# A change to a kernel

A Trainium2 kernel in raw Bass for eight cores. Each change is traced through the code before it is run; then its result is given, and at the end why.

## The inputs

From the reference program:

~~~python
D_MODEL = 1024
BATCH = 32
SEQ = 2048
DEPTH = 2
N_MIXERS = 2
N_MEM = 256
HG_HEADS = 8
HG_DK = D_MODEL // HG_HEADS
HG_DV = D_MODEL // HG_HEADS
D_MIX = HG_HEADS * HG_DV
HG_CHUNK = 16
CONV_WIDTH = 3
XA_HEADS = 4
XA_DH = 128
D_XA = XA_HEADS * XA_DH
D_IN = 4 * D_MIX + D_XA
D_CAT = D_MIX + D_XA
N_HGRN = (DEPTH + 1) // 2
N_CONV = DEPTH // 2
DN_ALPHA = (2 * DEPTH) ** 0.25
DN_BETA = (8 * DEPTH) ** -0.25
LN_EPS = 1e-5
RMS_EPS = 1e-5
kernel_name = "hgrn2_shortconv_memxattn_deepnorm_hybrid"
def setup_inputs(seed: int = 0) -> dict:
    key = jax.random.key(seed)
    ks = jax.random.split(key, 14)
    f32 = jnp.float32
    x = jax.random.normal(ks[0], (BATCH, SEQ, D_MODEL), f32)
    mem = jax.random.normal(ks[1], (BATCH, N_MEM, D_MODEL), f32)
    w_in = jax.random.normal(ks[2], (DEPTH, D_MODEL, D_IN), f32) * D_MODEL ** -0.5
    w_out = jax.random.normal(ks[3], (DEPTH, D_CAT, D_MODEL), f32) * (D_CAT ** -0.5 * DN_BETA)
    ln_g = 1.0 + 0.02 * jax.random.normal(ks[4], (DEPTH, D_MODEL), f32)
    ln_b = 0.02 * jax.random.normal(ks[5], (DEPTH, D_MODEL), f32)
    hgrn_lb_logits = 0.1 * jax.random.normal(ks[6], (N_HGRN + 1, D_MIX), f32)
    hgrn_norm_w = 1.0 + 0.02 * jax.random.normal(ks[7], (N_HGRN, HG_DV), f32)
    conv_w = jax.random.normal(ks[8], (N_CONV, CONV_WIDTH, D_MIX), f32) * CONV_WIDTH ** -0.5
    mem_ln_g = 1.0 + 0.02 * jax.random.normal(ks[9], (D_MODEL,), f32)
    mem_ln_b = 0.02 * jax.random.normal(ks[10], (D_MODEL,), f32)
    w_mem_kv = jax.random.normal(ks[11], (D_MODEL, 2 * D_XA), f32) * D_MODEL ** -0.5
    return {"x": x, "mem": mem, "w_in": w_in, "w_out": w_out, "ln_g": ln_g, "ln_b": ln_b,
            "hgrn_lb_logits": hgrn_lb_logits, "hgrn_norm_w": hgrn_norm_w, "conv_w": conv_w,
            "mem_ln_g": mem_ln_g, "mem_ln_b": mem_ln_b, "w_mem_kv": w_mem_kv}
~~~

## The kernel

This version passes the check below. Parts that the changes do not touch are left out, as marked.

~~~python
import numpy as np
from contextlib import ExitStack
import concourse.bass as bass
import concourse.mybir as mybir
from concourse.bass_utils import run_bass_kernel_spmd
F32 = mybir.dt.float32
BF16 = mybir.dt.bfloat16
AF = mybir.ActivationFunctionType
ALU = mybir.AluOpType
D = 1024
DIN = 4608
NMEM = 256
ST = 512
ALPHA = 4.0 ** 0.25
LN_EPS = 1e-5
RMS_EPS = 1e-5
XA_SCALE = 128.0 ** -0.5
NCORES = 8
RING = "ABCD"
BANKS = RING + "EFGH"
NPARTS = 9
NRES = 3
KEYS_BY_DMA = 24
PROBS_BY_DMA = 24
ROWS_BY_DMA = 2
CASTING = 24
CAT_SLOTS = {"h": 12, "x0": 5, "c": 11, "x1": 5}
class Queue:
    def __init__(self, eng):
        self.eng = eng
        self.met = {}
    def wait_ge(self, sem, value):
        if value > self.met.get(sem.name, 0):
            self.eng.wait_ge(sem, value)
            self.met[sem.name] = value
class Fills:
    def __init__(self):
        self.count = {b: 0 for b in BANKS}
        self.number = {}
        self.bank = {}
        self.turn = 0
    def next(self, bank, name):
        if bank is None:
            bank = RING[self.turn % len(RING)]
            self.turn += 1
        self.bank[name] = bank
        self.number[name] = self.count[bank]
        self.count[bank] += 1
        return bank, self.number[name]
SEMS = (
    ["full_" + b for b in BANKS] + ["drained_" + b for b in BANKS]
    + ["consts", "eps", "mhalf", "ident", "fresh", "zero", "params", "affine", "lng0", "lng1", "lbl", "lbp", "convw", "normw", "lbsig"]
    + ["mem_in0", "mem_in1", "mstat", "mvar", "mlog", "mrstd", "mneg", "mnorm", "mscale", "mtb", "ktok", "xtb0", "xtb1"]
    + [f"stage{i}" for i in range(9)] + ["recast", "bounce0", "bounce1", "wo_back0", "wo_back1"] + [f"x_raw{c}" for c in range(8)] + ["x_first0", "x_first1"]
    + [f"{n}{i}" for n in ("part", "back") for i in range(NPARTS)] + [f"wo_load{i}" for i in range(4)]
    + [f"{n}{i}" for n in ("x_res", "stored") for i in range(NRES)] + ["x_in0", "x_in1"]
    + ["lf", "en", "ed", "dgx", "rs", "rsg", "sq", "scan", "rho", "dsub", "carry", "dgd", "rho0", "ktb", "qtb", "ub", "state",
       "halo_in", "halo_out", "cv0", "cv1", "cv2", "mgate", "conv",
       "xmax", "xrec", "xp", "xpt", "lnst", "lnag", "lneps", "lnlog", "lnrstd", "lnc", "lnout", "xbb"]
)
class Kernel:
    def __init__(self, nc, es, nseq, slen):
        self.nc, self.nseq, self.slen = nc, nseq, slen
        self.nsub = slen // ST
        self.nsb = nseq * self.nsub
        self.nunits = 8 * self.nsb
        self.nsteps = self.nunits + 18
        self.sem = {n: es.enter_context(nc.semaphore(n)) for n in SEMS}
        self.fills = Fills()
        self.part_no = {}
        self.read_no = {}
        self.tile_no = {}
        self.tile_of_step = {}
        self.mtiles = 2 * nseq
        self.groups = [(0, 1)] + [(a, min(a + 2, nseq)) for a in range(1, nseq, 2)]
        for s in range(self.nsteps):
            for part in self.parts(s):
                self.part_no[part] = len(self.part_no)
            if s == PROBS_BY_DMA:
                self.by_pe_count = len(self.read_no)
            if self.memory_read(s):
                self.read_no[self.memory_read(s)] = len(self.read_no)
            if self.out_tile(s):
                self.tile_of_step[s] = len(self.tile_no)
                self.tile_no[self.out_tile(s)] = len(self.tile_no)
        self.tiles = list(self.tile_no)
        self.heads_list = list(self.read_no)
        self.part_list = list(self.part_no)
        self.cast_list = []
        begins = {}
        for s in range(self.nsteps):
            begins[s] = len(self.cast_list)
            self.cast_list += self.unit_casts(s) + self.other_casts(s)
        self.cast_no = {part: f for f, part in enumerate(self.cast_list)}
        self.stage_of, self.stage_turn, self.stage_before = [], [], []
        last, turns = {}, {}
        for f in range(len(self.cast_list)):
            if f < begins[8]:
                t = (0, 1, 5, 6, 7, 2, 3, 4)[f % 8]
            elif f < begins[15]:
                t = (0, 5, 6, 7)[f % 4]
            elif f < begins[18]:
                t = (0, 5, 6, 7, 8)[f % 5]
            else:
                t = (0, 1, 7, 8)[f % 4]
            self.stage_of.append(t)
            self.stage_before.append(last.get(t))
            turns[t] = turns.get(t, 0) + 1
            self.stage_turn.append(turns[t])
            last[t] = f
        self.stage_last = last
        self.bounce_after = max(f for f in range(begins[8]) if self.stage_of[f] == 1) + 1
        self.loads_of, self.backs_of = {}, {}
        loads, backs = [0] * NPARTS, [0] * NPARTS
        for part, n in self.part_no.items():
            r = n % NPARTS
            if part not in self.cast_no:
                loads[r] += 1
                self.loads_of[part] = loads[r]
            elif self.goes_back(part):
                backs[r] += 1
                self.backs_of[part] = backs[r]
        self.wo_loads, self.wo_fresh = {}, {}
        loads, layer = 0, 0
        for l, sb, tt in self.tiles:
            if tt == 0:
                self.wo_fresh[l, sb] = l != layer
                loads, layer = loads + (l != layer), l
                self.wo_loads[l, sb] = loads
    def has_unit(self, u):
        return 0 <= u < self.nunits
    def memory_read(self, s):
        it, j = divmod(s, 8)
        l, sb, h = (1, it - 2, j) if j < 4 else (0, it, j - 4)
        return (l, sb, h) if 0 <= sb < self.nsb else None
    def out_tile(self, s):
        it, j = divmod(s, 8)
        l, sb, tt = (1, it - 3, j + 2) if j < 2 else (0, it - 1, j - 2) if j < 6 else (1, it - 2, j - 6)
        return (l, sb, tt) if 0 <= sb < self.nsb else None
    def is_short(self, s):
        return self.has_unit(s) and not self.out_tile(s)
    def memory_parts(self, s):
        if 2 <= s <= 5:
            return [("k", 0, s - 2), ("w", 0, s - 2)]
        if 11 <= s <= 14 and self.nseq > 1:
            return [("k", 1, s - 11), ("w", 1, s - 11)]
        return []
    def part_groups(self, part):
        return range(1, len(self.groups)) if part[1] else (0,)
    def rows_by_pe(self, s):
        tile = self.out_tile(s - 1)
        return tile[1:] if tile and tile[0] == 0 and tile[1] < ROWS_BY_DMA else None
    def group_of(self, sq):
        return (sq + 1) // 2
    def memory_rows(self, s, after=0):
        s -= after
        if s == 0:
            return 1
        if 3 <= s and s - 1 < self.mtiles:
            return s - 1
        return None
    def memory_columns(self, n):
        return self.memT[0][:, :, n * 128:(n + 1) * 128] if n < 2 else self.memT[1][:, :, (n - 2) * 128:(n - 1) * 128]
    def group_columns(self, g):
        a, b = self.groups[g]
        return self.memT[0] if g == 0 else self.memT[1][:, :, (a - 1) * 256:(b - 1) * 256]
    def out_pieces(self, s):
        if 1 <= s < 5:
            return [("o", 0, s - 1)]
        if 5 <= s < 9:
            return [("o", 0, 2 * s - 6), ("o", 0, 2 * s - 5)]
        if 10 <= s < 18:
            n = s - 10
            return [("o", 1, i) for i in range((3 * n + 1) // 2, (3 * n + 4) // 2)]
        return []
    def unit_parts(self, s):
        return [(0, s, a) for a in (1, 0, 3, 2)] if self.has_unit(s) else []
    def other_parts(self, s):
        out = []
        if self.memory_read(s):
            l, sb, h = self.memory_read(s)
            out += [(l, 8 * sb + h, 4)]
        out += self.memory_parts(s)
        if self.has_unit(s - 14):
            out += [(1, s - 14, a) for a in (0, 1, 2, 3)]
        return out
    def parts(self, s):
        return self.unit_parts(s) + self.other_parts(s)
    def is_cast(self, part):
        if part[0] in ("k", "w"):
            return part[1] == 0
        return part[1] < (8 if part[0] else 16)
    def goes_back(self, part):
        return self.is_cast(part) and (part[0] != 0 or part[1] >= 8)
    def home(self, part):
        if part[0] in ("k", "w"):
            return (part[0], 0, part[2])
        return part[0], part[1] % 8 + (0 if part[0] else 8), part[2]
    def unit_casts(self, s):
        return [part for part in self.unit_parts(s) if self.is_cast(part)]
    def other_casts(self, s):
        return self.out_pieces(s) + [part for part in self.other_parts(s) if self.is_cast(part)]
    def ready(self, part):
        if part in self.cast_no:
            return self.sem["recast"], self.cast_no[part] + 1
        return self.sem[f"part{self.part_no[part] % NPARTS}"], 16 * self.loads_of[part]
    def written_back(self, part):
        return self.sem[f"back{self.part_no[part] % NPARTS}"], 16 * self.backs_of[part]
    def full(self, *name):
        f = self.fills
        return self.sem["full_" + f.bank[name]], f.number[name] + 1
    def drained(self, *name):
        f = self.fills
        return self.sem["drained_" + f.bank[name]], f.number[name] + 1
    def drain(self, *name):
        return self.sem["drained_" + self.fills.bank[name]]
    def psum(self, *name):
        return self.bank[self.fills.bank[name]]
    def cat(self, kind, n):
        return self.cats[kind][:, n % CAT_SLOTS[kind], :]
    def sb(self, es, name, shape, dt):
        return es.enter_context(self.nc.sbuf_tensor(name, list(shape), dt))
    def ps(self, es, name, shape, dt):
        return es.enter_context(self.nc.psum_tensor(name, list(shape), dt))
def io_tensors(k):
    nc, nt = k.nc, k.nseq * k.slen
    k.x_d = nc.dram_tensor("x", [nt, D], F32, kind="ExternalInput").ap()
    k.xt_d = nc.dram_tensor("xt", [8, 128, nt], F32, kind="ExternalInput").ap()
    k.mem_d = nc.dram_tensor("mem", [k.nseq * NMEM, D], F32, kind="ExternalInput").ap()
    k.win_d = nc.dram_tensor("w_in", [2, 36, 128, D], F32, kind="ExternalInput").ap()
    k.wout_d = nc.dram_tensor("w_out", [2, 12, 128, D], F32, kind="ExternalInput").ap()
    k.lng_d = nc.dram_tensor("ln_g", [2, D], F32, kind="ExternalInput").ap()
    k.lnb_d = nc.dram_tensor("ln_b", [2, D], F32, kind="ExternalInput").ap()
    k.lbl_d = nc.dram_tensor("hgrn_lb_logits", [128, 2, 8], F32, kind="ExternalInput").ap()
    k.nw_d = nc.dram_tensor("hgrn_norm_w", [128, 1], F32, kind="ExternalInput").ap()
    k.cw_d = nc.dram_tensor("conv_w", [128, 3, 8], F32, kind="ExternalInput").ap()
    k.mg_d = nc.dram_tensor("mem_ln_g", [1, D], F32, kind="ExternalInput").ap()
    k.mb_d = nc.dram_tensor("mem_ln_b", [1, D], F32, kind="ExternalInput").ap()
    k.wkv_d = nc.dram_tensor("w_mem_kv", [8, 128, D], F32, kind="ExternalInput").ap()
    k.y_d = nc.dram_tensor("y", [nt, D], F32, kind="ExternalOutput").ap()
    k.winB = nc.dram_tensor("winB", [2, 36, 128, D], BF16, kind="Internal").ap()
    k.woutB = nc.dram_tensor("woutB", [2, 12, 128, D], BF16, kind="Internal").ap()
    k.wkvB = nc.dram_tensor("wkvB", [8, 128, D], BF16, kind="Internal").ap()
    k.x1_d = nc.dram_tensor("x1", [nt, D], F32, kind="Internal").ap()
def weight_rows(part):
    if part[0] == "o":
        return part
    if part[0] in ("k", "w"):
        return "kv", 0, part[2] + (4 if part[0] == "w" else 0)
    l, u, a = part
    return "in", l, 32 + u % 8 if a == 4 else 4 * (u % 8) + a
def weights_f32(k, part):
    kind, l, row = weight_rows(part)
    return k.wout_d[l, row, :, :] if kind == "o" else k.wkv_d[row, :, :] if kind == "kv" else k.win_d[l, row, :, :]
def weights_bf16(k, part):
    kind, l, row = weight_rows(part)
    return k.woutB[l, row, :, :] if kind == "o" else k.wkvB[row, :, :] if kind == "kv" else k.winB[l, row, :, :]
def tiles(k, es):
    k.ident = k.sb(es, "ident", [128, 128], BF16)
    k.ones = k.sb(es, "ones", [128, 128], BF16)
    k.cmask = k.sb(es, "cmask", [128, 128], F32)
    k.lng = [k.sb(es, f"lng{l}", [128, D], F32) for l in range(2)]
    k.lnb = [k.sb(es, f"lnb{l}", [128, D], F32) for l in range(2)]
    k.KT = k.sb(es, "KT", [128, 4, k.nseq * 256], BF16)
    k.VV = k.sb(es, "VV", [128, 2 * k.nseq, 512], BF16)
    k.lbl = k.sb(es, "lbl", [128, 2, 8], F32)
    k.lbp = k.sb(es, "lbp", [128, 3, 8], F32)
    k.convw = k.sb(es, "convw", [128, 3, 8], F32)
    k.normw = k.sb(es, "normw", [128, 1], F32)
    k.mhalf = k.sb(es, "mhalf", [128, 1], F32)
    k.lneps = k.sb(es, "lneps", [128, 1], F32)
    k.rmseps = k.sb(es, "rmseps", [128, 1], F32)
    k.mstat = k.sb(es, "mstat", [128, 2, 6], F32)
    k.mmv = k.sb(es, "mmv", [128, 4], F32)
    k.wp = [k.sb(es, f"wp{i}", [128, 8, 128], BF16) for i in range(NPARTS)]
    k.xTa = [k.sb(es, f"xTa{i}", [128, 8, ST], BF16) for i in range(2)]
    k.W = [k.sb(es, f"W{h}", [128, 128], F32) for h in range(8)]
    k.bcar = k.sb(es, "bcar", [128, 8], F32)
    k.rho = k.sb(es, "rho", [128, 8, 5], F32)
    k.dg = [k.sb(es, f"dg{i}", [128, 8], F32) for i in range(2)]
    k.halo = k.sb(es, "halo", [128, 8, 2], F32)
    k.lnst = [k.sb(es, f"lnst{i}", [128, 2, 6], F32) for i in range(2)]
    k.lnmv = [k.sb(es, f"lnmv{i}", [128, 6], F32) for i in range(2)]
    k.wo = k.sb(es, "wo", [128, 2, 12, ST], BF16)
    k.xTb = [k.sb(es, f"xTb{i}", [128, 8, ST], BF16) for i in range(2)]
    k.xbb = [k.sb(es, f"xbb{i}", [128, D], BF16) for i in range(2)]
    k.xres = [k.sb(es, f"xres{i}", [128, D], F32) for i in range(NRES)]
    k.cats = {n: k.sb(es, "cat_" + n, [128, CAT_SLOTS[n], ST], BF16) for n in ("h", "x0")}
    late = k.sb(es, "cat_late", [128, CAT_SLOTS["c"] + CAT_SLOTS["x1"], ST], BF16)
    k.cats["c"], k.cats["x1"] = late[:, 0:CAT_SLOTS["c"], :], late[:, CAT_SLOTS["c"]:, :]
    k.stg = k.sb(es, "stg", [128, D], F32)
    k.bounce = [k.lnb[1][:, i * 512:(i + 1) * 512].bitcast(BF16) for i in range(2)]
    k.stage = [k.lng[1][:], k.lnb[1][:]] + [t[:] for t in k.xres]
    k.stage += [k.xTb[1][:, 4 * i:4 * i + 4, :].rearrange("p a f -> p (a f)").bitcast(F32) for i in range(2)] + [k.stg[:]]
    k.stage += [late[:, 7:11, :].rearrange("p a f -> p (a f)").bitcast(F32)]
    k.thf = k.sb(es, "thf", [128, ST], F32)
    k.qf = k.sb(es, "qf", [128, ST], F32)
    k.lf = k.sb(es, "lf", [128, ST], F32)
    k.Dt = k.sb(es, "Dt", [128, ST], F32)
    k.En = k.sb(es, "En", [128, ST], F32)
    k.rs = k.En
    k.gf = [k.sb(es, f"gf{i}", [128, ST], F32) for i in range(2)]
    k.vb = [k.sb(es, f"vb{i}", [128, ST], BF16) for i in range(2)]
    k.qtb = [k.sb(es, f"qtb{i}", [128, ST], BF16) for i in range(2)]
    k.ktb = k.sb(es, "ktb", [128, ST], BF16)
    k.ktok = k.sb(es, "ktok", [128, ST], BF16)
    k.Ab = k.sb(es, "Ab", [128, ST], BF16)
    k.Ub = k.sb(es, "Ub", [128, ST], BF16)
    k.sqb = k.sb(es, "sqb", [128, ST], BF16)
    k.zab = k.sb(es, "zab", [128, 2 * ST], F32)
    k.zaf, k.bcp = k.zab[:, 0:ST], k.zab[:, ST:2 * ST]
    k.ub = k.sb(es, "ub", [128, ST + 2], F32)
    k.sgcv = k.sb(es, "sgcv", [128, 2 * ST], F32)
    k.sg, k.cv = k.sgcv[:, 0:ST], k.sgcv[:, ST:2 * ST]
    k.mlg, k.mlb = k.zab[:, :], k.sgcv[:, :]
    k.mtb = k.ub[:, 0:ST].bitcast(BF16)
    k.memT = [k.xTb[0][:, 0:4, :].rearrange("p a f -> p (a f)").rearrange("p (k f) -> p k f", k=8),
              late[:, 0:12, :].rearrange("p a f -> p (a f)").rearrange("p (k f) -> p k f", k=8)]
    k.mt = [late[:, 12:16, :].rearrange("p a f -> p (a f)").bitcast(F32), k.xTb[0][:, 4:8, :].rearrange("p a f -> p (a f)").bitcast(F32)]
    k.qx = k.sb(es, "qx", [128, ST], BF16)
    k.nmx = k.sb(es, "nmx", [128, 4], F32)
    k.den = k.sb(es, "den", [128, 4], F32)
    k.rden = k.sb(es, "rden", [128, 4], F32)
    k.E = k.sb(es, "E", [128, 4, 256], F32)
    k.P = k.sb(es, "P", [128, 4, 256], BF16)
    k.PT = k.sb(es, "PT", [128, 4, 2, 128], BF16)
    k.xraw = [t[:] for t in (k.thf, k.qf, k.lf, k.Dt, k.En, k.gf[0], k.gf[1])] + [k.E[:, 2:4, :].rearrange("p a m -> p (a m)")]
    k.bank = {b: k.ps(es, "pb" + b, [128, ST], F32) for b in BANKS}
def projection(k, part):
    if part[0] in ("k", "w"):
        return part[0] * 2, part[1] * (k.nseq // 2), part[2]
    l, u, a = part
    if a == 4:
        return ("xq", l, u // 8, u % 8)
    return (("zq", "zf", "v", "zg"), ("za", "zb", "zc", "zs"))[l][a], u
def tensor_program(k, pe):
    T, S, F = k.nc.tensor, k.sem, k.fills
    def open_bank(b, *name):
        b, n = F.next(b, name)
        pe.wait_ge(S["drained_" + b], n)
        return k.bank[b], S["full_" + b]
    def weights(part):
        pe.wait_ge(*k.ready(part))
        return k.wp[k.part_no[part] % NPARTS]
    def project(part, xT):
        p, full = open_bank(None, *projection(k, part))
        wp = weights(part)
        for kc in range(8):
            if part == (0, 0, 1):
                pe.wait_ge(S[f"x_first{kc % 2}"], kc // 2 + 1)
            mm = T.matmul(p[:], lhsT=wp[:, kc, :], rhs=xT[:, kc, :], start=(kc == 0), stop=(kc == 7))
        mm.then_inc(full, 1)
    def project_rows(part, xT):
        p, full = open_bank(None, *projection(k, part))
        wp = weights(part)
        for c in range(4):
            cs = slice(c * 128, (c + 1) * 128)
            for kc in range(8):
                mm = T.matmul(p[:, cs], lhsT=xT[:, kc, cs], rhs=wp[:, kc, :], start=(kc == 0), stop=(kc == 7))
        mm.then_inc(full, 1)
    def memory_transposes(n):
        p, full = open_bank("E", "mt", n)
        pe.wait_ge(S["ident"], 1)
        pe.wait_ge(S["mtb"], n + 1)
        pb = p[:].bitcast(BF16).rearrange("p (k t) -> p k t", k=8)
        for kc in range(8):
            mm = T.transpose(out=pb[:, kc, :], in_=k.mtb[:, kc * 128:(kc + 1) * 128], identity=k.ident[:])
        mm.then_inc(full, 1)
    def memory_keys(part):
        wp = weights(part)
        for g in k.part_groups(part):
            cols = k.group_columns(g)
            n = cols.shape[2]
            p, full = open_bank(None, "kk", g, part[2])
            pe.wait_ge(*k.drained("mt", 2 * k.groups[g][1] - 1))
            for kc in range(8):
                mm = T.matmul(p[:, 0:n], lhsT=wp[:, kc, :], rhs=cols[:, kc, :], start=(kc == 0), stop=(kc == 7))
            mm.then_inc(full, 1)
    def memory_values(part):
        wp = weights(part)
        for g in k.part_groups(part):
            cols = k.group_columns(g)
            p, full = open_bank(None, "ww", g, part[2])
            pe.wait_ge(*k.drained("mt", 2 * k.groups[g][1] - 1))
            for mc in range(cols.shape[2] // 128):
                cs = slice(mc * 128, (mc + 1) * 128)
                for kc in range(8):
                    mm = T.matmul(p[:, cs], lhsT=cols[:, kc, cs], rhs=wp[:, kc, :], start=(kc == 0), stop=(kc == 7))
            mm.then_inc(full, 1)
    def unit_scores(u):
        pe.wait_ge(S["ktb"], u + 1)
        if u < KEYS_BY_DMA:
            p, full = open_bank("E", "kt", u)
            pb = p[:].bitcast(BF16)
            for c in range(4):
                cs = slice(c * 128, (c + 1) * 128)
                mm = T.transpose(out=pb[:, cs], in_=k.ktb[:, cs], identity=k.ident[:])
            mm.then_inc(full, 1)
# ... lines 399 to 404 left out
    def unit_state(u):
        p, full = open_bank("G", "ds", u)
        if u < KEYS_BY_DMA:
            pe.wait_ge(*k.drained("kt", u))
        else:
            pe.wait_ge(S["ktok"], 16 * (u - KEYS_BY_DMA + 1))
        pe.wait_ge(*k.drained("v", u))
        for c in range(4):
            cs = slice(c * 128, (c + 1) * 128)
            mm = T.matmul(p[:, cs], lhsT=k.ktok[:, cs], rhs=k.vb[u % 2][:, cs], start=True, stop=True)
        mm.then_inc(full, 1)
    def unit_out(u):
        p, full = open_bank("H", "o", u)
        pe.wait_ge(*k.drained("sc", u))
        pe.wait_ge(S["ub"], 4 * u + 4)
        for c in range(4):
            cs = slice(c * 128, (c + 1) * 128)
            T.matmul(p[:, cs], lhsT=k.vb[u % 2][:, cs], rhs=k.Ab[:, cs], start=True, stop=False)
            mm = T.matmul(p[:, cs], lhsT=k.Ub[:, cs], rhs=k.qtb[u % 2][:, cs], start=False, stop=True)
        mm.then_inc(full, 1)
    def unit_square_sums(u):
        pe.wait_ge(S["zero"], 1)
        p, full = open_bank("G", "ss", u)
        pe.wait_ge(S["sq"], u + 1)
        T.matmul(p[:], lhsT=k.ones[:], rhs=k.sqb[:], start=True, stop=True).then_inc(full, 1)
    def read_scores(l, sb, h):
        pe.wait_ge(*k.drained("xq", l, sb, h))
        sq = sb // k.nsub
        pe.wait_ge(*k.drained("kk", k.group_of(sq), h))
        for half, b in enumerate("FG"):
            p, full = open_bank(b, "xs", l, sb, h, half)
            for i in range(2):
                tt = 2 * half + i
                mm = T.matmul(p[:, i * 256:(i + 1) * 256], lhsT=k.qx[:, tt * 128:(tt + 1) * 128], rhs=k.KT[:, h, sq * 256:(sq + 1) * 256], start=True, stop=True)
            mm.then_inc(full, 1)
    def read_transposes(l, sb, h):
        p, full = open_bank("E", "pt", l, sb, h)
        pe.wait_ge(S["xp"], k.read_no[l, sb, h] + 1)
        pb = p[:].bitcast(BF16).rearrange("p (b t) -> p b t", b=8)
        for b in range(8):
            mm = T.transpose(out=pb[:, b, :], in_=k.P[:, b // 2, b % 2 * 128:(b % 2 + 1) * 128], identity=k.ident[:])
        mm.then_inc(full, 1)
    def read_values(l, sb, h):
        n = k.read_no[l, sb, h]
        sq = sb // k.nsub
        p, full = open_bank("E", "xv", l, sb, h)
        pe.wait_ge(*k.drained("ww", k.group_of(sq), h))
        if n < k.by_pe_count:
            pe.wait_ge(*k.drained("pt", l, sb, h))
        else:
            pe.wait_ge(S["xpt"], 16 * (n - k.by_pe_count + 1))
        for mc in range(2):
            mm = T.matmul(p[:].rearrange("p (a t) -> p a t", a=4), lhsT=k.VV[:, 2 * sq + mc, h * 128:(h + 1) * 128], rhs=k.PT[:, :, mc, :], start=(mc == 0), stop=(mc == 1))
        mm.then_inc(full, 1)
# ... lines 459 to 471 left out
    def transposes(sb, tt):
        p, full = open_bank("E", "yt", sb, tt)
        pe.wait_ge(S["xbb"], 4 * sb + tt + 1)
        pb = p[:].bitcast(BF16).rearrange("p (k t) -> p k t", k=8)
        for kc in range(8):
            mm = T.transpose(out=pb[:, kc, :], in_=k.xbb[tt % 2][:, kc * 128:(kc + 1) * 128], identity=k.ident[:])
        mm.then_inc(full, 1)
    def conv_part(v, a):
        if v % 8 == 0 and a == 0:
            if v // 8 < ROWS_BY_DMA:
                pe.wait_ge(*k.drained("yt", v // 8, 3))
            else:
                for i in range(2):
                    pe.wait_ge(S[f"xtb{i}"], 16 * 2 * (v // 8 + 1 - ROWS_BY_DMA))
        project((1, v, a), k.xTb[v // 8 % 2])
    def memory_projections(s):
        for part in k.memory_parts(s):
            if part[0] == "k":
                memory_keys(part)
            else:
                memory_values(part)
# ... lines 493 to 550 left out
def scalar_program(k, act):
    A, S = k.nc.scalar, k.sem
# ... lines 553 to 557 left out
    def memory_rstd(n):
        act.wait_ge(S["eps"], 1)
        act.wait_ge(S["mvar"], n + 1)
        A.activation(out=k.mmv[:, 1:2], in_=k.mmv[:, 1:2], func=AF.Ln, bias=k.lneps[:, 0:1]).then_inc(S["mlog"], 1)
        act.wait_ge(S["mlog"], n + 1)
        A.activation(out=k.mmv[:, 2:3], in_=k.mmv[:, 1:2], func=AF.Exp, scale=-0.5).then_inc(S["mrstd"], 1)
    def row_rstd(l, sb, tt):
        n = k.tile_no[l, sb, tt]
        mv = k.lnmv[n % 2]
        act.wait_ge(S["lneps"], n + 1)
        A.activation(out=mv[:, 2:3], in_=mv[:, 1:2], func=AF.Ln).then_inc(S["lnlog"], 1)
        act.wait_ge(S["lnlog"], n + 1)
        A.activation(out=mv[:, 2:3], in_=mv[:, 2:3], func=AF.Exp, scale=-0.5).then_inc(S["lnrstd"], 1)
    def memory_norm(n):
        act.wait_ge(S["mneg"], n + 1)
        A.activation(out=k.mt[n % 2], in_=k.mt[n % 2], func=AF.Identity, scale=k.mmv[:, 2:3], bias=k.mmv[:, 3:4]).then_inc(S["mnorm"], 1)
    def memory_columns(n):
        act.wait_ge(*k.full("mt", n))
        pb = k.psum("mt", n)[:].bitcast(BF16).rearrange("p (k t) -> p k t", k=8)
        A.copy(out=k.memory_columns(n), in_=pb).then_inc(k.drain("mt", n), 1)
    def memory_keys(g, h):
        a, b = k.groups[g]
        act.wait_ge(*k.full("kk", g, h))
        A.copy(out=k.KT[:, h, 256 * a:256 * b], in_=k.psum("kk", g, h)[:, 0:256 * (b - a)]).then_inc(k.drain("kk", g, h), 1)
    def memory_values(g, h):
        a, b = k.groups[g]
        act.wait_ge(*k.full("ww", g, h))
        A.copy(out=k.VV[:, 2 * a:2 * b, h * 128:(h + 1) * 128], in_=k.psum("ww", g, h)[:, 0:256 * (b - a)].rearrange("p (m f) -> p m f", f=128)).then_inc(k.drain("ww", g, h), 1)
    def unit_forget(u):
        act.wait_ge(S["ktb"], u)
        act.wait_ge(*k.full("zf", u))
        A.activation(out=k.thf[:], in_=k.psum("zf", u)[:], func=AF.Tanh, scale=0.5).then_inc(k.drain("zf", u), 1)
    def unit_query(u):
        act.wait_ge(S["qtb"], u)
        act.wait_ge(*k.full("zq", u))
        A.activation(out=k.qf[:], in_=k.psum("zq", u)[:], func=AF.Silu).then_inc(k.drain("zq", u), 1)
    def unit_gate(u):
        if u >= 2:
            act.wait_ge(*k.drained("o", u - 2))
        act.wait_ge(*k.full("zg", u))
        A.activation(out=k.gf[u % 2][:], in_=k.psum("zg", u)[:], func=AF.Silu).then_inc(k.drain("zg", u), 1)
    def unit_log(u):
        h = u % 8
        act.wait_ge(S["lbp"], 3)
        act.wait_ge(S["carry"], u)
        act.wait_ge(*k.drained("zf", u))
        A.activation(out=k.lf[:], in_=k.thf[:], func=AF.Ln, scale=k.lbp[:, 0, h:h + 1], bias=k.lbp[:, 1, h:h + 1]).then_inc(S["lf"], 1)
    def unit_value(u):
        if u >= 2:
            act.wait_ge(*k.full("o", u - 2))
        act.wait_ge(*k.full("v", u))
        A.copy(out=k.vb[u % 2][:], in_=k.psum("v", u)[:]).then_inc(k.drain("v", u), 1)
    def unit_decay(u):
        dg = k.dg[u % 2]
        act.wait_ge(S["ktb"], u)
        if u >= 2:
            act.wait_ge(*k.drained("o", u - 2))
        act.wait_ge(S["dsub"], u + 1)
        A.activation(out=k.En[:], in_=k.Dt[:], func=AF.Exp, scale=-1.0).then_inc(S["en"], 1)
        act.wait_ge(S["en"], u + 1)
        A.activation(out=k.Dt[:], in_=k.Dt[:], func=AF.Exp).then_inc(S["ed"], 1)
        act.wait_ge(S["dgd"], u + 1)
        A.activation(out=dg[:, 4:8], in_=dg[:, 0:4], func=AF.Exp).then_inc(S["dgx"], 1)
    def unit_squares(u):
        if u >= 1:
            act.wait_ge(*k.full("ss", u - 1))
        act.wait_ge(*k.full("o", u))
        A.activation(out=k.sqb[:], in_=k.psum("o", u)[:], func=AF.Square).then_inc(S["sq"], 1)
    def unit_rms(u):
        if u >= 1:
            act.wait_ge(*k.drained("o", u - 1))
        act.wait_ge(*k.full("ss", u))
        act.wait_ge(S["zero"], 1)
        act.wait_ge(S["ktb"], min(u + 2, k.nunits))
        A.activation(out=k.rs[:], in_=k.psum("ss", u)[:], func=AF.Ln, scale=1.0 / 128.0, bias=k.rmseps[:, 0:1]).then_inc(k.drain("ss", u), 1)
        act.wait_ge(*k.drained("ss", u))
        A.activation(out=k.rs[:], in_=k.rs[:], func=AF.Exp, scale=-0.5).then_inc(S["rs"], 1)
    def read_query(l, sb, h):
        n = k.read_no[l, sb, h]
        if n >= 1:
            act.wait_ge(*k.full("xs", *k.heads_list[n - 1], 1))
        act.wait_ge(*k.full("xq", l, sb, h))
        A.activation(out=k.qx[:], in_=k.psum("xq", l, sb, h)[:], func=AF.Copy, scale=XA_SCALE).then_inc(k.drain("xq", l, sb, h), 1)
    def read_exp(l, sb, h):
        n = k.read_no[l, sb, h]
        act.wait_ge(S["xmax"], 2 * n + 2)
        act.wait_ge(S["xrec"], n)
        act.wait_ge(S["xp"], n)
        act.wait_ge(S["ident"], 1)
        for tt in range(4):
            name = ("xs", l, sb, h, tt // 2)
            op = A.activation(out=k.E[:, tt, :], in_=k.psum(*name)[:, tt % 2 * 256:(tt % 2 + 1) * 256], func=AF.Exp, bias=k.nmx[:, tt:tt + 1], accum_out=k.den[:, tt:tt + 1])
            if tt % 2:
                op.then_inc(k.drain(*name), 1)
    def read_probs(l, sb, h):
        n = k.read_no[l, sb, h]
        if n > k.by_pe_count:
            act.wait_ge(S["xpt"], 16 * (n - k.by_pe_count))
        elif n >= 1:
            act.wait_ge(*k.full("pt", *k.heads_list[n - 1]))
        act.wait_ge(S["xrec"], n + 1)
        for tt in range(4):
            op = A.activation(out=k.P[:, tt, :], in_=k.E[:, tt, :], func=AF.Copy, scale=k.rden[:, tt:tt + 1])
        op.then_inc(S["xp"], 1)
    def read_out(l, sb, h):
        kind, n = ("x0", "x1")[l], 4 * sb + h
        old = n - CAT_SLOTS[kind]
        if old >= 0:
            act.wait_ge(*k.full("y", l, old // 4, 3, 1))
        elif l == 1:
            act.wait_ge(*k.full("ww", len(k.groups) - 1, 3))
        act.wait_ge(*k.full("xv", l, sb, h))
        A.copy(out=k.cat(kind, n), in_=k.psum("xv", l, sb, h)[:]).then_inc(k.drain("xv", l, sb, h), 1)
    def row_cast(l, sb, tt):
        old = 4 * sb + tt - 2
        if old >= 4 * ROWS_BY_DMA:
            act.wait_ge(S[f"xtb{tt % 2}"], 16 * ((old - 4 * ROWS_BY_DMA) // 2 + 1))
        elif old >= 0:
            act.wait_ge(*k.full("yt", old // 4, old % 4))
        n = k.tile_no[l, sb, tt]
        act.wait_ge(S["lnout"], n + 1)
        A.copy(out=k.xbb[tt % 2][:], in_=k.xres[n % NRES][:]).then_inc(S["xbb"], 1)
    def conv_a(v):
        act.wait_ge(S["mtb"], k.mtiles)
        act.wait_ge(S["mgate"], v)
        act.wait_ge(*k.full("za", v))
        A.copy(out=k.zaf[:], in_=k.psum("za", v)[:]).then_inc(k.drain("za", v), 1)
    def conv_b(v):
        if v >= 1:
            act.wait_ge(*k.drained("zc", v - 1))
        act.wait_ge(*k.full("zb", v))
        A.copy(out=k.bcp[:], in_=k.psum("zb", v)[:]).then_inc(k.drain("zb", v), 1)
    def conv_gate(v):
        act.wait_ge(S["conv"], v)
        act.wait_ge(*k.full("zs", v))
        A.activation(out=k.sg[:], in_=k.psum("zs", v)[:], func=AF.Silu).then_inc(k.drain("zs", v), 1)
    def conv_tap2(v):
        c = v % 8
        act.wait_ge(S["convw"], 16)
        act.wait_ge(S["conv"], v)
        act.wait_ge(*k.drained("zc", v))
        A.activation(out=k.cv[:], in_=k.ub[:, 2:ST + 2], func=AF.Copy, scale=k.convw[:, 2, c:c + 1]).then_inc(S["cv0"], 1)
# ... lines 700 to 728 left out
        for part in k.memory_parts(s):
# ... lines 730 to 752 left out
def vector_program(k, dve):
    V, S = k.nc.vector, k.sem
# ... lines 755 to 760 left out
    def memory_stats(n):
        dve.wait_ge(S[f"mem_in{n % 2}"], 16 * (n // 2 + 1))
        dve.wait_ge(S["mnorm"], n)
        for hf in range(2):
            V.bn_stats(out=k.mstat[:, hf, :], in_=k.mt[n % 2][:, hf * 512:(hf + 1) * 512]).then_inc(S["mstat"], 1)
        dve.wait_ge(S["mstat"], 2 * n + 2)
        V.bn_aggr(out=k.mmv[:, 0:2], in_=k.mstat[:].rearrange("p a b -> p (a b)")).then_inc(S["mvar"], 1)
    def memory_shift(n):
        dve.wait_ge(S["mrstd"], n + 1)
        V.scalar_tensor_tensor(out=k.mmv[:, 3:4], in0=k.mmv[:, 0:1], scalar=-1.0, in1=k.mmv[:, 2:3], op0=ALU.mult, op1=ALU.mult).then_inc(S["mneg"], 1)
    def memory_affine(n):
        mt = k.mt[n % 2]
        dve.wait_ge(S["mnorm"], n + 1)
        dve.wait_ge(S["affine"], 32)
        V.tensor_tensor(out=mt, in0=mt, in1=k.mlg, op=ALU.mult).then_inc(S["mscale"], 1)
        dve.wait_ge(S["mscale"], n + 1)
        if n >= 1:
            dve.wait_ge(*k.full("mt", n - 1))
        V.tensor_tensor(out=k.mtb, in0=mt, in1=k.mlb, op=ALU.add).then_inc(S["mtb"], 1)
# ... lines 780 to 789 left out
    def begins(u):
        return u // 8 % k.nsub == 0
    def closes(u):
        return u // 8 % k.nsub == k.nsub - 1
    def feature_major(sb, tt):
        if sb == 0:
            dve.wait_ge(*k.full("ww", 0, 3))
            dve.wait_ge(S["mtb"], k.mtiles)
        else:
            for t in (5, 6):
                dve.wait_ge(S["recast"], k.stage_last[t] + 1)
        dve.wait_ge(*k.full("yt", sb, tt))
        pb = k.psum("yt", sb, tt)[:].bitcast(BF16).rearrange("p (k t) -> p k t", k=8)
        V.tensor_copy(k.xTb[sb][:, :, tt * 128:(tt + 1) * 128], pb).then_inc(k.drain("yt", sb, tt), 1)
    def unit_scores(u):
        if u < KEYS_BY_DMA:
            if u >= 1:
                dve.wait_ge(*k.full("ds", u - 1))
            dve.wait_ge(*k.full("kt", u))
            V.tensor_copy(k.ktok[:], k.psum("kt", u)[:].bitcast(BF16)[:, 0:ST]).then_inc(k.drain("kt", u), 1)
        if u >= 1:
            dve.wait_ge(*k.full("o", u - 1))
        dve.wait_ge(*k.full("sc", u))
        dve.wait_ge(S["ident"], 1)
        V.tensor_tensor(out=k.Ab[:].rearrange("p (c t) -> p c t", c=4), in0=k.psum("sc", u)[:].rearrange("p (c t) -> p c t", c=4),
                        in1=k.cmask[:].unsqueeze(1).to_broadcast([128, 4, 128]), op=ALU.mult).then_inc(k.drain("sc", u), 1)
# ... lines 816 to 864 left out
    def unit_out(u):
        dve.wait_ge(S["rs"], u + 1)
        dve.wait_ge(*k.drained("zg", u))
        V.tensor_tensor(out=k.rs[:], in0=k.rs[:], in1=k.gf[u % 2][:], op=ALU.mult).then_inc(S["rsg"], 1)
        dve.wait_ge(S["rsg"], u + 1)
        dve.wait_ge(S["normw"], 16)
        old = u - CAT_SLOTS["h"]
        if old >= 0:
            dve.wait_ge(*k.full("y", 0, old // 8, 3, 1))
        dve.wait_ge(S["sq"], u + 1)
        V.scalar_tensor_tensor(out=k.cat("h", u), in0=k.psum("o", u)[:], scalar=k.normw[:, 0:1], in1=k.rs[:], op0=ALU.mult, op1=ALU.mult).then_inc(k.drain("o", u), 1)
    def memory_done():
        dve.wait_ge(*k.full("ww", len(k.groups) - 1, 3))
    def read_max(l, sb, h):
        n = k.read_no[l, sb, h]
        if n >= 1:
            dve.wait_ge(*k.drained("xs", *k.heads_list[n - 1], 1))
        for half in range(2):
            name = ("xs", l, sb, h, half)
            dve.wait_ge(*k.full(*name))
            V.tensor_reduce(out=k.nmx[:, 2 * half:2 * half + 2], in_=k.psum(*name)[:].rearrange("p (t m) -> p t m", t=2), axis=mybir.AxisListType.X, op=ALU.max, negate=True).then_inc(S["xmax"], 1)
    def read_reciprocal(l, sb, h):
        n = k.read_no[l, sb, h]
        dve.wait_ge(S["xp"], n)
        dve.wait_ge(*k.drained("xs", l, sb, h, 1))
        V.reciprocal(out=k.rden[:], in_=k.den[:]).then_inc(S["xrec"], 1)
    def read_columns(l, sb, h):
        n = k.read_no[l, sb, h]
        if n >= 1:
            dve.wait_ge(*k.full("xv", *k.heads_list[n - 1]))
        dve.wait_ge(*k.full("pt", l, sb, h))
        V.tensor_copy(k.PT[:].rearrange("p a b t -> p (a b t)"), k.psum("pt", l, sb, h)[:].bitcast(BF16)).then_inc(k.drain("pt", l, sb, h), 1)
# ... lines 897 to 910 left out
    def normalise(l, sb, tt):
        n = k.tile_no[l, sb, tt]
        xr, mv = k.xres[n % NRES], k.lnmv[n % 2]
        dve.wait_ge(S[f"lng{l}"], 32)
        V.scalar_tensor_tensor(out=xr[:], in0=xr[:], scalar=mv[:, 0:1], in1=k.lng[l][:], op0=ALU.subtract, op1=ALU.mult).then_inc(S["lnc"], 1)
        dve.wait_ge(S["lnc"], n + 1)
        dve.wait_ge(S["lnrstd"], n + 1)
        V.scalar_tensor_tensor(out=xr[:], in0=xr[:], scalar=mv[:, 2:3], in1=k.lnb[l][:], op0=ALU.mult, op1=ALU.add).then_inc(S["lnout"], 1)
    def conv_product(v):
        dve.wait_ge(S["cv0"], v)
        dve.wait_ge(S["halo_out"], v)
        dve.wait_ge(S["halo_in"], v + 1)
        dve.wait_ge(*k.drained("zb", v))
        dve.wait_ge(*k.full("zc", v))
        V.tensor_tensor(out=k.ub[:, 2:ST + 2], in0=k.psum("zc", v)[:], in1=k.bcp[:], op=ALU.mult).then_inc(k.drain("zc", v), 1)
    def conv_taps(v):
        c = v % 8
        dve.wait_ge(*k.drained("zc", v))
        dve.wait_ge(S["cv0"], v + 1)
        V.scalar_tensor_tensor(out=k.cv[:], in0=k.ub[:, 1:ST + 1], scalar=k.convw[:, 1, c:c + 1], in1=k.cv[:], op0=ALU.mult, op1=ALU.add).then_inc(S["cv1"], 1)
        dve.wait_ge(S["cv1"], v + 1)
        V.scalar_tensor_tensor(out=k.cv[:], in0=k.ub[:, 0:ST], scalar=k.convw[:, 0, c:c + 1], in1=k.cv[:], op0=ALU.mult, op1=ALU.add).then_inc(S["cv2"], 1)
    def conv_out(v):
        dve.wait_ge(S["cv2"], v + 1)
        dve.wait_ge(S["mgate"], v + 1)
        old = v - CAT_SLOTS["c"]
        if old >= 0:
            dve.wait_ge(*k.full("y", 1, old // 8, 3, 1))
        else:
            memory_done()
            if v >= 7:
                dve.wait_ge(S["recast"], k.stage_last[8] + 1)
        V.tensor_tensor(out=k.cat("c", v), in0=k.sg[:], in1=k.cv[:], op=ALU.mult).then_inc(S["conv"], 1)
# ... lines 944 to 983 left out
def pool_program(k, pool):
    P, S = k.nc.gpsimd, k.sem
    def load_x(sb):
        if sb >= 2:
            pool.wait_ge(*k.full("v", 8 * (sb - 2) + 7))
            pool.wait_ge(*k.full("xq", 0, sb - 2, 3))
        P.dma_start(out=k.xTa[sb % 2][:], in_=k.xt_d[:, :, sb * ST:(sb + 1) * ST].rearrange("k p t -> p k t")).then_inc(S[f"x_in{sb % 2}"], 16)
    def rstd(tile):
        n = k.tile_no[tile]
        mv = k.lnmv[n % 2]
        pool.wait_ge(S["mhalf"], 1)
        pool.wait_ge(S["lneps"], n + 1)
        P.tensor_tensor(out=mv[:, 2:3], in0=mv[:, 1:2], in1=k.mhalf[:], op=ALU.pow).then_inc(S["lnrstd"], 1)
    def halo_in(v):
        pool.wait_ge(*k.full("mt", k.mtiles - 1))
        pool.wait_ge(S["cv2"], v)
        if v // 8 % k.nsub == 0:
            P.memset(k.ub[:, 0:2], 0.0).then_inc(S["halo_in"], 1)
        else:
            pool.wait_ge(S["halo_out"], v - 7)
            P.tensor_copy(k.ub[:, 0:2], k.halo[:, v % 8, :]).then_inc(S["halo_in"], 1)
    def halo_out(v):
        pool.wait_ge(*k.drained("zc", v))
        pool.wait_ge(S["halo_in"], v + 1)
        P.tensor_copy(k.halo[:, v % 8, :], k.ub[:, ST:ST + 2]).then_inc(S["halo_out"], 1)
    def gate(v):
        pool.wait_ge(*k.drained("za", v))
        pool.wait_ge(*k.drained("zs", v))
        P.tensor_tensor(out=k.sg[:], in0=k.zaf[:], in1=k.sg[:], op=ALU.mult).then_inc(S["mgate"], 1)
# ... lines 1013 to 1035 left out
    for part in first[:2]:
# ... lines 1037 to 1041 left out
    for part in first[2:]:
# ... lines 1043 to 1057 left out
        for part in k.other_casts(s):
# ... lines 1059 to 1061 left out
        for part in k.unit_casts(s + 1):
# ... lines 1063 to 1067 left out
def sync_program(k, sp):
    Y, S = k.nc.sync, k.sem
# ... lines 1070 to 1083 left out
    def write_back(upto):
        for f in range(done["casts"], upto):
            part = k.cast_list[f]
            if part[:2] == ("o", 1):
                sp.wait_ge(S["recast"], f + 1)
                Y.dma_start(out=weights_bf16(k, part), in_=k.bounce[part[2] % 2]).then_inc(S[f"bounce{part[2] % 2}"], 16)
            elif part[0] != "o" and k.goes_back(part):
                sp.wait_ge(S["recast"], f + 1)
                n = k.part_no[part]
                Y.dma_start(out=weights_bf16(k, part), in_=k.wp[n % NPARTS][:].rearrange("p k j -> p (k j)")).then_inc(S[f"back{n % NPARTS}"], 16)
        done["casts"] = max(upto, done["casts"])
    def load_part(part):
        n = k.part_no[part]
        sp.wait_ge(*k.written_back(k.home(part)))
        old = k.part_list[n - NPARTS]
        sp.wait_ge(*k.full(*projection(k, old)))
        if k.goes_back(old):
            sp.wait_ge(*k.written_back(old))
        Y.dma_start(out=k.wp[n % NPARTS][:].rearrange("p k j -> p (k j)"), in_=weights_bf16(k, part)).then_inc(S[f"part{n % NPARTS}"], 16)
    def write_back_out(half, g):
        rows = slice(6 * half + 3 * g, 6 * half + 3 * g + 3)
        sp.wait_ge(S["recast"], k.cast_no["o", 0, 6 * half + 5] + 1)
        Y.dma_start(out=k.woutB[0, rows, :, :].rearrange("q p f -> p q f"), in_=k.wo[:, half, 6 * g:6 * g + 6, :].rearrange("p (q k) f -> p q (k f)", q=3)).then_inc(S[f"wo_back{half}"], 16)
    def load_out(l, sb, half):
        sp.wait_ge(*k.full("y", *k.tiles[k.tile_no[l, sb, 0] - 1], half))
        sp.wait_ge(S[f"wo_back{half}"], 32)
        for i in range(2):
            sp.wait_ge(S[f"bounce{i}"], 16 * 6)
        for g in range(2):
            rows = slice(6 * half + 3 * g, 6 * half + 3 * g + 3)
            Y.dma_start(out=k.wo[:, half, 6 * g:6 * g + 6, :].rearrange("p (q k) f -> p q (k f)", q=3), in_=k.woutB[l, rows, :, :].rearrange("q p f -> p q f")).then_inc(S[f"wo_load{half * 2 + g}"], 16)
# ... lines 1115 to 1128 left out
    def store_rows(l, sb, tt):
        n = k.tile_no[l, sb, tt]
        rows = slice(sb * ST + tt * 128, sb * ST + (tt + 1) * 128)
        sp.wait_ge(S["lnout"], n + 1)
        Y.dma_start(out=(k.y_d if l else k.x1_d)[rows, :], in_=k.xres[n % NRES][:]).then_inc(S[f"stored{n % NRES}"], 16)
    def load_memory(n):
        if n >= 2:
            sp.wait_ge(S["mtb"], n - 1)
        Y.dma_start(out=k.mt[n % 2], in_=k.mem_d[n * 128:(n + 1) * 128, :]).then_inc(S[f"mem_in{n % 2}"], 16)
    def transpose_keys(u):
        sp.wait_ge(S["ktb"], u + 1)
        sp.wait_ge(*k.full("ds", u - 1))
        Y.dma_start_transpose(out=k.ktok[:].rearrange("p (c f) -> p c f", c=4), in_=k.ktb[:]).then_inc(S["ktok"], 16)
    def transpose_probs(l, sb, h):
        n = k.read_no[l, sb, h]
        sp.wait_ge(S["xp"], n + 1)
        sp.wait_ge(*k.full("xv", *k.heads_list[n - 1]))
        Y.dma_start_transpose(out=k.PT[:].rearrange("p a b t -> p (a b) t"), in_=k.P[:].rearrange("p a m -> p (a m)")).then_inc(S["xpt"], 16)
    def transpose_rows(sb, tt):
        sp.wait_ge(*k.full("zs", 8 * sb - 9))
        sp.wait_ge(*k.full("xq", 1, sb - 2, 3))
        sp.wait_ge(S["xbb"], 4 * sb + tt + 1)
        Y.dma_start_transpose(out=k.xTb[sb % 2][:, :, tt * 128:(tt + 1) * 128], in_=k.xbb[tt % 2][:]).then_inc(S[f"xtb{tt % 2}"], 16)
    def load_norm(l):
        Y.dma_start(out=k.lng[l][:], in_=k.lng_d[l:l + 1, :].partition_broadcast(128)).then_inc(S[f"lng{l}"], 16)
        Y.dma_start(out=k.lnb[l][:], in_=k.lnb_d[l:l + 1, :].partition_broadcast(128)).then_inc(S[f"lng{l}"], 16)
    def load_affine():
        Y.dma_start(out=k.mlg, in_=k.mg_d[0:1, :].partition_broadcast(128)).then_inc(S["affine"], 16)
        Y.dma_start(out=k.mlb, in_=k.mb_d[0:1, :].partition_broadcast(128)).then_inc(S["affine"], 16)
# ... lines 1158 to 1164 left out
    for part in k.unit_casts(0)[1:]:
        stage(part)
    load_affine()
    for s in range(k.nsteps + 2):
# ... lines 1169 to 1172 left out
        for part in k.unit_parts(s):
            if not k.is_cast(part):
                load_part(part)
            elif s > 0:
# ... lines 1177 to 1179 left out
        for part in k.other_casts(s):
            stage(part)
        if k.other_casts(s - 1) or k.unit_casts(s):
            write_back(k.cast_no[(k.unit_casts(s) or k.other_casts(s - 1))[-1]] + 1)
        before = k.out_tile(s - 2)
        if before and before[0] == 0 and ROWS_BY_DMA <= before[1] and before[2] < 3:
            transpose_rows(*before[1:])
        loads = [part for part in k.other_parts(s) if not k.is_cast(part)]
        if k.memory_read(s):
            for part in loads[:1]:
# ... lines 1190 to 1195 left out
        for part in loads[:min(2, max(0, len(loads) - 1))]:
# ... lines 1197 to 1199 left out
        for part in loads[2:max(2, len(loads) - 1)]:
# ... lines 1201 to 1203 left out
        for part in loads[-1:]:
            load_part(part)
        before = k.out_tile(s - 1)
# ... lines 1207 to 1235 left out
_NC_CACHE = {}
def _layout_w_in(w):
    wk = w.reshape(2, 8, 128, DIN)
    mix = wk[..., :4096].reshape(2, 8, 128, 4, 8, 128).transpose(0, 4, 3, 2, 1, 5).reshape(2, 32, 128, D)
    xa = wk[..., 4096:].reshape(2, 8, 128, 4, 128).transpose(0, 3, 2, 1, 4).reshape(2, 4, 128, D)
    return np.ascontiguousarray(np.concatenate([mix, xa], axis=1))
def _layout_w_out(w):
    wk = w.reshape(2, 6, 2, 128, 2, ST).transpose(0, 4, 1, 3, 2, 5)
    return np.ascontiguousarray(wk.reshape(2, 12, 128, D))
def _layout_w_kv(w):
    return np.ascontiguousarray(w.reshape(8, 128, 8, 128).transpose(2, 1, 0, 3).reshape(8, 128, D))
def _columns(v):
    return np.ascontiguousarray(v.reshape(-1, 8, 128).transpose(2, 0, 1))
# ... lines 1249 to 1280 left out
~~~

## The check

Each version is built for the chip and then run in the instruction-level simulator with its race detector on. The run must end, and the outputs must be finite and agree with the reference within bounds. A version can fail by a data race, a semaphore race, a deadlock, NaN or inf, wrong values, a read of memory that it has not written, or a refusal by the build. The simulator fills memory that was never written with NaN and refuses most reads of bytes that still belong to an earlier tile. The race detector takes semaphore waits and drains, with what follows from them, as order. Queue order serves between TensorE's matmuls and transposes, except in the row-tile case below; on another engine it does not order a compute instruction's write after an earlier compute instruction's read, whatever the distance. It also counts as data races, when nothing orders them, two engines on one PSUM bank and 32-partition quadrant, reads included; two matmuls from different row tiles of one tiling mode into one bank and quadrant; and two Pool instructions in which different Q7 cores both read or both write the same 16 partitions, the cores being counted from each operand's start partition. A wait on an engine's compute instruction covers its earlier compute instructions. Most reads of SBUF or PSUM bytes last written under another tensor's name are refused, padding included.

## Change 1, to the kernel above

~~~diff
--- before.py
+++ after.py
@@ -186,16 +186,18 @@
         return out
     def parts(self, s):
         return self.unit_parts(s) + self.other_parts(s)
+    def back_early(self, part):
+        return part[2] == 4 or part[1] % 8 >= 4
     def is_cast(self, part):
         if part[0] in ("k", "w"):
             return part[1] == 0
-        return part[1] < (8 if part[0] else 16)
+        return part[1] < (8 if part[0] or self.back_early(part) else 16)
     def goes_back(self, part):
-        return self.is_cast(part) and (part[0] != 0 or part[1] >= 8)
+        return self.is_cast(part) and (part[0] != 0 or part[1] >= 8 or self.back_early(part))
     def home(self, part):
         if part[0] in ("k", "w"):
             return (part[0], 0, part[2])
-        return part[0], part[1] % 8 + (0 if part[0] else 8), part[2]
+        return part[0], part[1] % 8 + (0 if part[0] or self.back_early(part) else 8), part[2]
     def unit_casts(self, s):
         return [part for part in self.unit_parts(s) if self.is_cast(part)]
     def other_casts(self, s):
~~~

### Trace

1. Hunk by hunk.
 - New `back_early(part)`: index 4, or `part[1] % 8 >= 4`.
 - `is_cast`: layer-0 early parts are cast for u < 8 instead of 16, which alters `cast_list`, `cast_no`, `begins`, `stage_of` and `loads_of`.
 - `goes_back`: early parts of u < 8 join `backs_of` and the `back{r}` counts.
 - `home`: early parts map to u % 8 without the added 8. Buffers: `wp`, `winB`, `stage`.

2. Which parts move? Layer-0 units 4 to 7 are now cast and written back, and units 12 to 15 are loaded. Units 0 to 3 are still cast twice, with the write-back at 8 to 11. The query parts (0,h,4), cast at steps 4 to 7, go back there; (0,8+h,4) at steps 12 to 15 is loaded. Keys "k" and "w" return early in `is_cast` and `home`, and `part[0] != 0` short-circuits for them. "o" pieces never reach `goes_back`, since `write_back` tests `part[0] != "o"` first.

3. Does every load have a written home? `load_part((0,12,1))` waits on `written_back((0,4,1))`, which is cast and goes back, so `backs_of` has it. (0,20,1) also maps to (0,4,1); (0,16,1) maps to (0,8,1). (0,8,4) and (0,16,4) map to (0,0,4). `weights_bf16` gives row 4*(u%8)+a, or 32+u%8, equal for part and home. One write per `winB` row, then waited reads.

4. Is a write-back issued before sync waits for it? At s=4, `write_back` runs through `unit_casts(4)[-1]`; (0,0,4) follows at s=5 through unit 5. Their loads come at s=12.

5. Slots at step 12. `part_no` is unchanged. Step 10 has 4 parts, step 11 has 6, so (0,12,1) replaces (0,10,0), then (0,10,3), (0,10,2), (0,11,1). Those write-backs are issued at s=10 and s=11, and `load_part` waits on both `full` and `written_back(old)`. (0,13,1) replaces (k,1,0), itself a load, so only `full` matters.

6. Early steps: `write_back` at s=5 now waits for recast of (0,5,2). Step 4 has 7 parts, so its slot held (0,4,0), and PE must have reached step 4. Those casts were staged on sync already. For pool's slot reuse, step 5's last part (w,0,3) replaces (0,0,4), whose write-back is issued at s=5 ahead of step 6's staging. Pool's `cast` is left out; the same slots already held written-back "k" and "w" parts.

7. Semaphore order on `back{r}`: two writes of one slot are nine or more parts apart, in the same order in `part_no` and `cast_list`. The load side is printed: a new load waits for `full(old)`, so PE has consumed the earlier count of `part{r}`.

8. Stage assignment. Nothing before `begins[8]` moves, so `bounce_after` and the `xres` stages keep their values. Steps 12 to 14 lose 15 casts and step 15 loses 5. From step 16 on the shift is 20, a multiple of both 4 and 5, so those stages agree with the earlier version. Step 15 keeps five casts, covering all of stages 0, 5, 6, 7, 8. `stage_last` and the waits on it are recomputed.

9. Could bounce stall staging? Step 13 now casts only ("o",1,5); step 14 casts pieces 6, 7 and (1,0,0..3). With four stages, (1,0,3) follows piece 7's stage. Piece 7 needs bounce 1 freed from piece 5, whose loop `write_back` at s=14 comes after staging. The earlier version has the same shape: (1,0,2) followed piece 7, and at step 16 (1,2,3) followed piece 10, which needs piece 8 out. `done["casts"] = max(...)` suggests another caller of `write_back`, but `stage` is left out; the printed lines settle neither side.

10. Write-back at s=12: `unit_casts(12)` is empty, so the fallback `other_casts(11)[-1]` is piece 2. Steps 10 to 17 each have an "o" piece, so the fallback is not an empty list at steps 12 to 18.

11. Loads at step 12 are now [(0,8,4), k, w]. The `loads[:1]` branch under `memory_read` and the later slices have partly left-out bodies; the same split serves five loads at steps 24 and later, starting with a query part.

12. New operands: none; the added DMAs are `wp` to `winB` and back in bf16, the forms already used. The Trainium skill's DMA page says completion order needs the semaphore, and `sp.wait_ge(*k.written_back(k.home(part)))` supplies it.

13. Weighing: the three predicates agree on every part, and waits and indices follow from them. The riskiest new access is the load of (0,12,1) from `winB`, closed by that home wait. The remaining doubt is staging against bounce in step 9, a possible deadlock in unseen lines. The forecast is a pass.

Verdict before the run: it passes the check (chance of passing: 77 in 100).

### Result

The version passed the check. It also gave the right result on a Trainium2 chip.

## Why change 1 passed

A near version deadlocked:

~~~text
DeadlockException: Deadlock detected!
simulate(): machine quiescent with 5 timeline(s) still parked — deadlock:
  Core 0: SP waits for an instruction of its own.
  Core 0: SP is stuck at I-42750 (EventSemaphore, just before kernel.py:1103): back8 (Sem185) is 64 and must be >= 80. SP I-42756 (DMACopy, kernel.py:1094) would add 16, but comes 6 instructions after this wait, on the same engine.
  Core 0: PE is stuck at I-2305 (EventSemaphore, just before kernel.py:352): part8 (Sem176) is 32 and must be >= 48. SP I-42751 (DMACopy, kernel.py:1103) would add 16, but comes 1 instruction after I-42750, where SP is stuck; 119 more instructions would add to it.
[cut]
~~~

From that version to this one:

~~~diff
--- before.py
+++ after.py
@@ -25,5 +25,4 @@
 ROWS_BY_DMA = 2
 CASTING = 24
-EARLY_BACK = 4
 CAT_SLOTS = {"h": 12, "x0": 5, "c": 11, "x1": 5}
 class Queue:
@@ -188,14 +187,16 @@
     def parts(self, s):
         return self.unit_parts(s) + self.other_parts(s)
+    def back_early(self, part):
+        return part[2] == 4 or part[1] % 8 >= 4
     def is_cast(self, part):
         if part[0] in ("k", "w"):
             return part[1] == 0
-        return part[1] < (8 if part[0] else 8 + EARLY_BACK)
+        return part[1] < (8 if part[0] or self.back_early(part) else 16)
     def goes_back(self, part):
-        return self.is_cast(part) and (part[0] != 0 or part[1] >= EARLY_BACK)
+        return self.is_cast(part) and (part[0] != 0 or part[1] >= 8 or self.back_early(part))
     def home(self, part):
         if part[0] in ("k", "w"):
             return (part[0], 0, part[2])
-        return part[0], part[1] % 8 + (8 if part[0] == 0 and part[1] % 8 < EARLY_BACK else 0), part[2]
+        return part[0], part[1] % 8 + (0 if part[0] or self.back_early(part) else 8), part[2]
     def unit_casts(self, s):
         return [part for part in self.unit_parts(s) if self.is_cast(part)]
~~~

The tight place is slot reuse at step 15. On sync, the loop over `k.unit_parts(s)` calls `load_part` before that step's `write_back`, and a query cast at step s goes back only at step s+1.

Parts 80, (0,10,4), and 89, (0,15,3), share slot 8. `load_part((0,15,3))` would wait on `k.written_back(old)` if (0,10,4) were a write-back. The new `is_cast` makes it a load through `part[2] == 4`, so `goes_back(old)` is false and for `old` only `full` is awaited. The queries of units 0 to 3 go back instead; their slots pass next to casts, not to `load_part`.

The near version cast every layer-0 part below 12 but loaded unit 15. Its slot-8 write-backs are parts 26, 35, 44, 53, 80: four give 64, the fifth 80. Sync waited for 80 ahead of its own `write_back`; PE waited for the third slot-8 load, 48. The message prints counts, not parts; the recount names the pair.

The deciding rule, from code and message: a queue must not wait for a DMA that it issues later. In the earlier kernel (0,10,4) went back too, but unit 15 was cast, so `load_part` never met it.

The trace in hindsight. The outcome was right, with the decisive pair untraced. Recounting finds one claim too wide: step 6 says that the same slots already held written-back "k" and "w" parts, but those parts (12, 13, 18, 19, 25, 26, 32, 33) never use slot 2, which now holds the written-back part 20, (0,4,1). Step 5 had the right test, `old` against its write-back, but stopped at steps 12 and 13: (0,12,1) after (0,10,0), and (0,13,1) after (k,1,0). It did not reach (0,15,3) after (0,10,4). Step 4 noted that (0,0,4) goes back one step late, yet step 13 named the home wait as the riskiest, while the near run broke on the wait for `old`. Step 6 leaned on the left-out `cast`, step 9 on `stage`, and step 11 on partly hidden loops. The pass settles step 9's bounce doubt for this version.

To carry over. When a change moves parts between cast-with-write-back and load, pair each load with the part nine earlier in its slot, through every step of the transition. Check that the older part's write-back is issued earlier on the same queue than the load's wait.
